# A change to a kernel

A Trainium2 kernel in raw Bass. Each change is traced through the code before it is run; then its result is given, and at the end why.

## The inputs

From the reference program:

~~~python
D_MODEL = 1024
BATCH = 1
SEQ = 256
DEPTH = 2
EXPAND = 2
D_INNER = EXPAND * D_MODEL
N_MEM = 256
EPS = 1e-6
NEG = -1e30
BIG = 1e30
POOL_WINDOWS = (2, 4, 8, 16)
POOL_WIDTH = 3 * D_INNER // 8
POOL_GROUP = POOL_WIDTH // len(POOL_WINDOWS)
RET_HEADS = 4
RET_DK = 128
RET_DV = 192
RET_CHUNK = 128
ROPE_BASE = 10000.0
MEM_HEADS = 4
MEM_DH = 128
MEM_WIDTH = MEM_HEADS * MEM_DH
NSA_HEADS = 12
NSA_KV = 2
NSA_HPG = NSA_HEADS // NSA_KV
NSA_DH = 128
CMP_BLOCK = 32
CMP_STRIDE = 16
CMP_HIDDEN = 256
SLC_BLOCK = 64
SLC_TOPK = 8
WINDOW = 512
NSA_QBLOCK = 32
REL_BUCKETS = 32
REL_MAX_DIST = 128
EVEN_SPLITS = (POOL_WIDTH, RET_HEADS * RET_DK, RET_HEADS * RET_DK, RET_HEADS * RET_DV, MEM_WIDTH, D_INNER)
ODD_SPLITS = (NSA_HEADS * NSA_DH,) + (NSA_KV * NSA_DH,) * 6 + (3 * NSA_HEADS, MEM_WIDTH, D_INNER)
EVEN_COLS = sum(EVEN_SPLITS)
ODD_COLS = sum(ODD_SPLITS)
GRID_W = 64
NA_HEADS = 8
NA_HEAD_DIM = 64
NA_WIN_ROWS = 8
NA_WIN_COLS = 16
MLA_HEADS = 8
MLA_Q_RANK = 384
def setup_inputs(seed=0):
    out = dict(first_inputs(seed))
    for name, value in second_inputs(seed + 1).items():
        if name != "x":
            out[name + "_2"] = value
    return out
def setup_inputs(seed=0):
    import zlib
    import numpy as np
    out = dict(_drawn_inputs(seed))
    spreads = {}
    factors = {'mem_norm_g': 8.0,
     'od_cmp_pe': 3.039,
     'od_cmp_b1': 8.0,
     'norm_mix_2': 7.392,
     'na_rpb_2': 6.171,
     'mla_q_norm_2': 8.0,
     'mla_kv_norm_2': 8.0,
     'norm_moe_2': 3.784,
     'norm_ple_2': 178.154,
     'norm_final_2': 181.211}
    for name, (base, spread) in spreads.items():
        noise = np.random.default_rng([zlib.crc32(name.encode()), seed]).standard_normal(out[name].shape)
        drawn = base * np.exp(spread * noise) if base else spread * noise
        out[name] = __import__('jax').numpy.asarray(drawn.astype(out[name].dtype))
    for name, factor in factors.items():
        out[name] = (out[name] * factor).astype(out[name].dtype)
    return out
~~~

## The kernel

This version passes the check below. Parts that the changes do not touch are left out, as marked.

~~~python
from contextlib import ExitStack
import numpy as np
import concourse.bass as bass
from concourse import mybir
ALU = mybir.AluOpType
ACT = mybir.ActivationFunctionType
F32 = mybir.dt.float32
AX = mybir.AxisListType.X
P = 128
T = 256
TT = T // P
D = 1024
KC = D // P
EPS = 1e-6
NEG = -1e30
RING = 12
SLOT = 2048
RH, RDK, RDV = 4, 128, 192
HALFV = RDV // 2
MH = 4
NH, NKV, HPG = 12, 2, 6
CB, CS, NCMP = 32, 16, 15
BUCKETS = 32
WIN = (2, 4, 8, 16)
PAD = 16
BIASW = 384
LAYERS = 2
NAH, NAD = 8, 64
NADR, NADC = 15, 31
GRIDW = 64
MLH, MLN, MLR, MLV = 8, 64, 32, 64
QR, KVR = 384, 256
NE, CAP = 16, 32
NBIAS = 5 * NADC + GRIDW
GC_MEM, GC_EVEN, GC_ODD, GC_POOL, GC_B1, GC_L = 0, 8, 16, 24, 32, 36
GL = 29
GROWS = GC_L + LAYERS * GL
# ... lines 38 to 41 left out
    def put(name, a):
        a = np.asarray(a, np.float32).reshape(P, -1)
        at[name] = (sum(c.shape[1] for c in cols), a.shape[1])
        cols.append(a)
# ... lines 46 to 80 left out
    def __init__(self, eng, sem):
        self.eng, self.sem, self.base, self.n, self.saved = eng, sem, 0, 0, []
    def link(self, ins):
        self.n += 1
        ins.then_inc(self.sem, 1)
        self.eng.wait_ge(self.sem, self.base + self.n)
    def enter(self, i, stride):
        self.saved.append((self.base, self.n, stride))
        self.base, self.n = self.base + self.n + i * stride, 0
    def leave(self, trips):
        base, n, stride = self.saved.pop()
        assert self.n == stride, ("steps of a loop's body", self.n, stride)
        self.base, self.n = base, n + trips * stride
class Ring:
    def __init__(self):
        self.n, self.extra, self.saved = 0, 0, []
    def next(self):
        n = self.n
        self.n += 1
        return n % RING, n // RING + 1 + self.extra, n
    def enter(self, i, units):
        assert units % RING == 0
        self.saved.append((self.n, self.extra, units))
        self.extra = self.extra + i * (units // RING)
    def leave(self, trips):
        start, extra, units = self.saved.pop()
        assert self.n - start == units, ("units of a loop's body", self.n - start, units)
        self.n, self.extra = start + units * trips, extra
def attention(heads, fill, s="S", t="T", v="V"):
    fill = list(fill)
    take = lambda: [fill.pop(0)] if fill else []
    out = [(s, 0)] + take()
    for h in range(heads):
        if h + 1 < heads:
            out += [(s, h + 1)]
        out += [(t, h)] + take() + [(v, h)]
    return out + fill
def proj(name, *idx):
    return [("proj", name, i) for i in idx]
EVEN = (proj("e_xq", 0, 1) + proj("e_mk", 0, 1) + proj("e_mv", 0, 1)
        + attention(MH, proj("e_gate", 8, 9) + proj("e_rq", 0, 1) + proj("e_rk", 0))
        + proj("e_rk", 1) + proj("e_rv", 0) + [("qkT", i) for i in range(4)] + proj("e_rv", 1, 2)
        + proj("e_za", 0)
        + [("RS", 0)] + proj("e_gate", 4) + [("RS", 1), ("RO", 0)] + proj("e_gate", 5)
        + [("RS", 2), ("RT", 0), ("RO", 1)] + proj("e_gate", 6) + proj("e_za", 1)
        + [("RS", 3), ("RT", 1), ("RO", 2)] + proj("e_gate", 7, 0) + proj("e_za", 2)
        + [("RT", 2), ("RO", 3)] + proj("e_gate", 1) + proj("e_za", 3)
        + [("RT", 3)] + proj("e_gate", 2, 3) + proj("pool", 0, 1, 2, 3) + [("out", 0)])
ODD = (proj("o_xq", 0, 1) + proj("o_mk", 0, 1) + proj("o_mv", 0, 1)
       + attention(MH, proj("o_gate", 6, 7) + proj("o_kc", 0) + proj("o_vc", 0) + proj("o_ks", 0))
       + proj("o_kw", 0) + proj("o_vs", 0) + proj("o_vw", 0) + proj("o_gl", 0) + proj("o_q", 0) + [("cmp", 0)]
       + proj("o_gate", 0)
       + [("NS", 0)] + proj("o_q", 1)
       + [e for h, f in enumerate([("o_gate", 1), ("o_q", 2), ("o_gate", 2), ("o_q", 3), ("o_gate", 3), ("o_q", 4),
                                   ("o_gate", 4), ("o_q", 5), None, ("o_gate", 5), None, None])
          for e in [("NT", h)] + ([("NS", h + 1)] if h + 1 < NH else [])
          + (proj(*f) if f else []) + [("NV", h)]]
       + [("out", 1)])
LATENT_AT = 5
_NA = attention(NAH, proj("ql", 0, 1) + proj("kvl", 0) + proj("kr", 0) + proj("ga", 0, 1, 2, 3))
_ML = attention(MLH, proj("gb", 0, 1, 2, 3) + proj("ya", 0, 1, 2, 3))
LAYER = (proj("naq", 0, 1) + proj("nak", 0, 1) + proj("nav", 0, 1)
         + [(e[0], e[1]) if e[0] != "proj" else e for e in _NA[:-1]] + [("latent", 0)] + _NA[-1:]
         + [("LN", 0)] + proj("wq", 0, 1, 2, 3) + proj("wkv", 0, 1, 2, 3, 4, 5) + [("QT", i) for i in range(4)]
         + [(e[0], e[1] + NAH) if e[0] != "proj" else e for e in _ML]
         + proj("yb", 0, 1, 2, 3) + [("out", 2)])
PLE_A = [("pT", 0)] + proj("pw", 0, 1, 2, 3)
PLE_B = proj("pg", 0, 1, 2, 3)
FIRST_TASKS = [e[1:] for e in EVEN + ODD if e[0] == "proj"]
LAYER_TASKS = [e[1:] for e in LAYER + PLE_A + PLE_B if e[0] == "proj"]
PBANKS = 3
def task_at(l, name, i):
    if l is None:
        k = FIRST_TASKS.index((name, i))
        return k, k % PBANKS, k // PBANKS + 1
    k = LAYER_TASKS.index((name, i))
    b = k % PBANKS
    before = len(range(b, len(FIRST_TASKS), PBANKS))
    per = len(range(b, len(LAYER_TASKS), PBANKS))
    return k, b, before + k // PBANKS + 1 + l * per
OUT_ROWS = {0: [(1536 + 256 * i, P) for i in range(2)] + [(768 + 192 * i, HALFV) for i in range(4)]
# ... lines 162 to 164 left out
OUT_CHUNKS = {0: [16, 18, 8, 10, 12, 14, 0, 2, 4, 6], 1: [12, 14, 0, 2, 4, 6, 8, 10], 2: [0, 2, 4, 6]}
SHARE = {"pool": 4, "wq": 2, "wkv": 3, "ya": 2, "yb": 2, "pw": 2}
def units_of(entry):
    if entry[0] == "proj":
        name, i = entry[1:]
        n = SHARE.get(name, 1)
        return [(name, i // n)] if i % n == 0 else []
    if entry[0] == "out":
        return [("out", entry[1], i) for i in range(len(OUT_ROWS[entry[1]]))]
    if entry[0] == "cmp":
        return [("cmp1", i) for i in range(8)] + [("cmp2", 0)]
    return []
FIRST_UNITS = [u for e in EVEN + ODD for u in units_of(e)]
LAYER_UNITS = [u for e in LAYER for u in units_of(e)]
MOE_UNITS = 12
PLE_UNITS = [u for e in PLE_A + PLE_B for u in units_of(e)]
PER_LAYER = len(LAYER_UNITS) + NE * MOE_UNITS + len(PLE_UNITS)
def build(nc, a, out, at):
    ctx = ExitStack()
    with ctx:
        def sem(name):
            return ctx.enter_context(nc.semaphore(name))
        ring = ctx.enter_context(nc.sbuf_tensor("ring", [P, RING * SLOT], F32))
        WORDS = 28500
        big = ctx.enter_context(nc.sbuf_tensor("big", [P, WORDS], F32))
        banks = [ctx.enter_context(nc.psum_tensor(f"bank{i}", [P, 512], F32)) for i in range(8)]
        scratch = nc.dram_tensor("bias_rows", [NH, 512], F32, kind="Internal").ap()
        bias_tiles = nc.dram_tensor("bias_tiles", [P, NH, BIASW], F32, kind="Internal").ap()
        rpb_rows = nc.dram_tensor("rpb_rows", [LAYERS, P, NAH, NBIAS], F32, kind="Internal").ap()
        top = [0]
        def take(words):
            top[0] += words
            assert top[0] <= WORDS, top[0]
            return top[0] - words
        def view(off, rows, *dims, start=0):
            n = int(np.prod(dims))
            v = big[start:start + rows, off:off + n]
            if len(dims) == 1:
                return v
            names = "abcd"[:len(dims)]
            return v.rearrange(f"p ({' '.join(names)}) -> p {' '.join(names)}",
                               **{c: d for c, d in zip(names, dims)})
        def strided(off, rows, *dims):
            return bass.AP(big, off, [[WORDS, rows]] + [list(d) for d in dims])
# ... lines 209 to 214 left out
        def con(name):
            o, n = at[name]
            return big[:, con_at + o:con_at + o + n]
# ... lines 218 to 230 left out
        G = view(G_at, P, 20, T)
# ... lines 232 to 240 left out
        xq_at = take(3072)
        e_xq, e_mk, e_mv = (view(xq_at + 1024 * i, P, *d) for i, d in enumerate([(4, T), (4, T), (TT, 512)]))
        pooled = view(xq_at, HALFV, 8, T)
        rr_at = take(2048)
# ... lines 245 to 257 left out
        qT = view(qT_at, P, NH, T)
        o_xq, o_mk, o_mv = (view(qT_at + 1024 * i, P, *d) for i, d in enumerate([(4, T), (4, T), (TT, 512)]))
        ksw = view(take(2 * NKV * T), P, 2, NKV, T)
        vsw_at = G_at + 16 * T
# ... lines 262 to 264 left out
        S_W = 528
# ... lines 266 to 278 left out
        na_at = take(3072)
        naq, nak, nav = (view(na_at + 1024 * i, P, *d) for i, d in enumerate([(4, T), (4, T), (TT, 512)]))
        mlT = view(na_at, P, 4, T)
        B_at = take(4096)
        B = view(B_at, P, NAH, TT, T)
        KT, QT = view(B_at, MLN + MLR, MLH, T), view(B_at + 2048, MLN + MLR, MLH, T)
        F_at = take(NAH * NBIAS)
        Fb = view(F_at, P, NAH, NBIAS)
        Q = view(F_at, P, TT, MLH, MLN + MLR)
# ... lines 288 to 326 left out
        sc_done, negmax, exp_done, recip_done = sem("scores_done"), sem("negmax"), sem("exp_done"), sem("recip_done")
        probs_ready, pT_psum, pT_ready, pv_done, pv_read = (
            sem(n) for n in ("probs_ready", "pT_psum", "pT_ready", "pv_done", "pv_read"))
        n_sc, n_read, n_max, n_exp, n_fac, n_probs, n_tp, n_pT, n_pv, n_y = (
            sem("nsa_" + n) for n in ("scores", "scores_read", "max", "exp", "factor", "probs", "pT_psum", "pT", "pv", "y"))
        qkT_psum, qkT_ready = sem("qkT_psum"), sem("qkT_ready")
# ... lines 333 to 353 left out
        def done(eng, ins, s, n):
            ins.then_inc(s, 1)
            eng.wait_ge(s, n)
        waited = sem("waited")
        def stand(eng):
            eng.sem_inc(waited, 1)
        N1, N2 = len(FIRST_TASKS), len(LAYER_TASKS)
        def done_count(l, k):
            return k + 1 if l is None else N1 + k + 1 + l * N2
        def wait_done(eng, l, name, i):
            eng.wait_ge(proj_done, done_count(l, task_at(l, name, i)[0]))
        def wait_evicted(eng, l, name, i):
            _, b, n = task_at(l, name, i)
            eng.wait_ge(evict[b], n)
        def bank_of(l, name, i):
            return banks[task_at(l, name, i)[1]]
        def inc_evicted(ins, l, name, i):
            return ins.then_inc(evict[task_at(l, name, i)[1]], 1)
        def att_at(l, h):
            return h if l is None else 2 * MH + h + l * (NAH + MLH)
        def norm_at(l, j):
            return j if l is None else 4 + j + 3 * l
        def normT_at(l, j):
            return j if l is None else 3 + j + 3 * l
        def out_at(l, j):
            return j if l is None else 2 + l
        def wait_norm_src(eng, l, j):
# ... lines 381 to 390 left out
            if l is not None:
                eng.wait_ge(gl_ready, l + 1 if l is not LAYERS else LAYERS)
        G_OF = {"e_gate": lambda i: (HALFV, 2 * i) if i < 8 else (P, 16 + 2 * (i - 8)),
                "o_gate": lambda i: (P, 2 * i)}
        GATES = [t for t in FIRST_TASKS if t[0] in G_OF]
        block = ctx.enter_context(nc.Block())
        @block.sync
        def _(sp):
# ... lines 399 to 405 left out
            def slot_view(s, rows, *dims):
                v = ring[0:rows, s * SLOT:s * SLOT + int(np.prod(dims))]
                return v.rearrange("p (a b) -> p a b", a=dims[0]) if len(dims) == 2 else \
                    v.rearrange("p (a b c) -> p a b c", a=dims[0], b=dims[1])
            def load(src, rows, *dims):
                s, rnd, n = w.next()
                if n >= RING:
                    sp.wait_ge(begun, n - RING + 2 + (rnd - n // RING - 1) * RING)
                sp.dma_start(slot_view(s, rows, *dims), src).then_inc(units_in[s], 16)
            def tall(m, c0, n):
                load(m[:, c0:c0 + n].rearrange("(k p) c -> p k c", p=P), P, KC, n)
            def wide(m, r0, rows):
                load(m[r0:r0 + 2 * rows, :].rearrange("(k p) c -> p k c", p=rows), rows, 2, D)
# ... lines 419 to 447 left out
            def flat(m, *lead):
                return m.rearrange("l e d f -> (l e d) f") if len(m.shape) == 4 else m.rearrange("l d f -> (l d) f")
            def rows_of(m, l, n, r0, rows, c0, cols):
                return flat(m)[bass.ds(l * n + r0, rows), c0:c0 + cols]
            def tall_l(m, l, n, c0, cols, r0=0, rows=None):
                rows = rows or n
                load(rows_of(m, l, n, r0, rows, c0, cols).rearrange("(k p) c -> p k c", p=P), P, rows // P, cols)
            with sp.Fori(0, LAYERS) as l:
                w.enter(l, PER_LAYER)
                for unit in LAYER_UNITS:
# ... lines 458 to 466 left out
                    elif name == "wkv":
                        tall_l(a["mla_wkv_up_2"], l, KVR, 512 * i, 512)
                    elif name in ("ya", "yb"):
                        tall_l(a["w_na_o_2"] if name == "ya" else a["w_mla_o_2"], l, 512, 512 * i, 512)
                    else:
                        tall_l(a["w_out_2"], l, D, 0, D, OUT_ROWS[2][unit[2]][0], 256)
# ... lines 473 to 496 left out
        def _(pe):
            mm = nc.tensor.matmul
            w = Ring()
            class Unit:
                def __init__(s):
                    s.slot, rnd, _ = w.next()
                    pe.wait_ge(units_in[s.slot], 16 * rnd)
                    s.first = True
                def at(s, rows, *dims):
                    v = ring[0:rows, s.slot * SLOT:s.slot * SLOT + int(np.prod(dims))]
                    return v.rearrange("p (a b) -> p a b", a=dims[0])
                def mark(s, ins):
                    if s.first:
                        ins.then_inc(begun, 1)
                        s.first = False
                    return ins
            unit = [None]
            def tr(dst, src):
                rows = src.shape[0]
                return nc.tensor.transpose(dst, src, ident[0:rows, 0:rows])
            def norm_T(l, j):
                pe.wait_ge(u_ready, 2 * (normT_at(l, j) + 1))
                for b in range(4):
                    for k in range(2 * b, 2 * b + 2):
                        for t in range(TT):
                            ins = tr(banks[4 + b][:, (k % 2) * T + t * P:(k % 2) * T + (t + 1) * P],
                                     u[:, t, k * P:(k + 1) * P])
                    ins.then_inc(uT_psum, 1)
            def wait_uT(l, j):
                pe.wait_ge(uT_ready, 6 * (normT_at(l, j) + 1))
            def feat(bank, wv, width, src, k_n, chunks=2):
                for c in range(chunks):
                    for k in range(k_n):
                        ins = unit[0].mark(mm(bank[0:width, c * T:(c + 1) * T], wv[:, k, c * width:(c + 1) * width],
                                              src[:, k, :], start=k == 0, stop=k == k_n - 1))
                return ins
            def tok(bank, wv, n, src, k_n, c0=0):
                for t in range(TT):
                    for k in range(k_n):
                        ins = unit[0].mark(mm(bank[:, t * T:t * T + n], src[:, k, t * P:(t + 1) * P],
                                              wv[:, k, c0:c0 + n], start=k == 0, stop=k == k_n - 1))
                return ins
            def project(l, name, i):
                k, b, n = task_at(l, name, i)
                if i % SHARE.get(name, 1) == 0:
                    unit[0] = Unit()
                if not isinstance(n, int) or n > 1:
                    pe.wait_ge(evict[b], n - 1)
                bank, U = banks[b], unit[0]
                if name in ("e_mk", "o_mk"):
                    ins = feat(bank, U.at(P, KC, 256), P, memT, KC)
                elif name in ("e_mv", "o_mv"):
                    ins = tok(bank, U.at(P, KC, 256), 256, memT, KC)
                elif name == "e_za" or (name == "e_gate" and i < 8):
                    ins = feat(bank, U.at(P, KC, 2 * HALFV), HALFV, uT, KC)
                elif name in ("e_rq", "e_rk", "e_rv", "o_vs", "o_vw", "nav", "kvl"):
# ... lines 553 to 568 left out
                elif name == "wkv":
# ... lines 570 to 576 left out
                    else:
                        for t in range(TT):
                            for kk in range(2):
                                vals = wv[:, kk, :].rearrange("p (h s) -> p h s", h=4)[:, :, MLN:MLN + MLV]
                                ins = mm(bank[:, t * T:(t + 1) * T].rearrange("p (h s) -> p h s", h=4),
                                         lnkv[:, kk, t * P:(t + 1) * P], vals, start=kk == 0, stop=kk == 1)
                elif name in ("ya", "yb"):
                    src = naT if name == "ya" else mlT
                    if name == "ya" and i == 0:
                        pe.wait_ge(pv_read, att_at(l, NAH - 1) + 1)
                    if name == "yb" and i == 0:
                        pe.wait_ge(pv_read, att_at(l, NAH + MLH - 1) + 1)
                    ins = feat(bank, U.at(P, 4, 512)[:, :, (i % 2) * 256:(i % 2 + 1) * 256], P, src, 4)
                elif name == "pw":
# ... lines 591 to 598 left out
            def scores(l, h, i, kind):
                bank = banks[3 + h % 2]
                if not isinstance(i, int) or i >= 2:
                    pe.wait_ge(exp_done, 2 * (i - 1))
                if kind == "e" and h == 0:
# ... lines 604 to 625 left out
                ins.then_inc(sc_done, 1)
            def probs_T(h, i, src):
                pe.wait_ge(probs_ready, i + 1)
                if not isinstance(i, int) or i >= 2:
                    pe.wait_ge(pT_ready, i - 1)
                for kt in range(TT):
                    for t in range(TT):
                        ins = tr(banks[5 + h % 2][:, kt * T + t * P:kt * T + (t + 1) * P],
                                 src[:, h % 2, t, kt * P:(kt + 1) * P])
                ins.then_inc(pT_psum, 1)
            def values(l, h, i, kind):
                pe.wait_ge(pT_ready, i + 1)
                if not isinstance(i, int) or i >= 2:
                    pe.wait_ge(pv_read, i - 1)
                n, p0 = P, 0
                for kt in range(TT):
                    if kind in "eo":
                        v = (e_mv if kind == "e" else o_mv)[:, kt, h * P:(h + 1) * P]
                        pt = (e_pT if kind == "e" else o_pT)[:, h % 2, kt, :]
                    else:
                        n, p0 = NAD, NAD * (h % 2)
                        hh = h % NAH
                        v = (nav if kind == "na" else mlv)[:, kt, hh * NAD:(hh + 1) * NAD]
                        pt = b_pT[:, h % 2, kt, :]
                    ins = mm(banks[7][p0:p0 + n, (h % 2) * T:(h % 2 + 1) * T], v, pt, start=kt == 0, stop=kt == TT - 1)
                ins.then_inc(pv_done, 1)
            def out_proj(l, j):
                for b in range(PBANKS):
                    tasks = (FIRST_TASKS if l is None else LAYER_TASKS)
                    last = {0: ("pool", 3), 1: ("o_gate", 5), 2: ("yb", 3)}[j]
                    k = tasks.index(last)
                    name, i = tasks[k - (k - b) % PBANKS]
# ... lines 658 to 660 left out
                if j == 1:
                    pe.wait_ge(pv_read, 2 * MH)
                if j == 2:
                    pe.wait_ge(exp_done, 2 * att_at(l, NAH + MLH))
                    pe.wait_ge(merged, 4 * (l + 1))
                src = G
                n = len(OUT_ROWS[j])
                for i, (_, rows) in enumerate(OUT_ROWS[j]):
                    U = Unit()
                    if j == 1 and i >= 2:
                        pe.wait_ge(n_y, 2 * (i - 2) + 2)
                    wv = U.at(rows, 2, D)
                    for kk in range(2):
# ... lines 674 to 690 left out
            for j, plan in enumerate((EVEN, ODD)):
                kind = "eo"[j]
                P_, _ = (e_P, e_pT) if j == 0 else (o_P, o_pT)
# ... lines 694 to 696 left out
                for entry in plan:
# ... lines 698 to 729 left out
                    elif what == "RO":
                        pe.wait_ge(r_att, h + 1)
                        if h == 0:
                            pe.wait_ge(pv_read, MH)
                            for c in range(3):
                                wait_evicted(pe, None, "e_rv", c)
# ... lines 736 to 753 left out
                    elif what == "cmp":
                        pe.wait_ge(exp_done, 4 * MH)
                        pe.wait_ge(pT_ready, 2 * MH)
                        pe.wait_ge(pv_read, 2 * MH)
                        for kv in range(2):
                            pe.wait_ge(c_x, kv + 1)
                            for part in range(4):
                                U = Unit()
# ... lines 762 to 769 left out
                        U = Unit()
# ... lines 771 to 779 left out
                    elif what == "NS":
# ... lines 781 to 785 left out
                        if h % 2 == 0:
                            wait_evicted(pe, None, "o_q", h // 2)
                        if h >= 1:
                            pe.wait_ge(n_read, h)
# ... lines 790 to 797 left out
                        ins.then_inc(n_sc, 1)
                    elif what == "NT":
                        pe.wait_ge(n_probs, h + 1)
                        if h >= 1:
# ... lines 802 to 804 left out
                                ins = tr(banks[5][:, br * T + t * P:br * T + (t + 1) * P], strided(
                                    sx_at + (h % 2) * 2 * S_W + t * S_W + br * T, P, (1, P)))
                        ins.then_inc(n_tp, 1)
                        for br in range(2):
                            tr(banks[6][:, br * P:(br + 1) * P], strided(
                                sx_at + (h % 2) * 2 * S_W + S_W + br * T + P, P, (1, P)))
                        for t in range(TT):
                            ins = tr(banks[6][0:NCMP, T + t * P:T + (t + 1) * P], strided(
                                sx_at + (h % 2) * 2 * S_W + t * S_W + 2 * T, P, (1, NCMP)))
                        ins.then_inc(n_tp, 1)
                    elif what == "NV":
                        pe.wait_ge(n_pT, 3 * (h + 1))
                        if h >= 2:
                            pe.wait_ge(n_y, h - 1)
                        g = h // HPG
                        dst = banks[7][:, (h % 2) * T:(h % 2 + 1) * T]
                        pa = npT[h % 2]
                        mm(dst, vcmp[:, g, :], view(pa + 768, NCMP, T), start=True, stop=False)
                        for br in range(2):
                            mm(dst, vsw[:, br, 0, g * P:(g + 1) * P], view(pa + br * T, P, T), start=False, stop=False)
                        for br in range(2):
                            ins = mm(dst[:, P:T], vsw[:, br, 1, g * P:(g + 1) * P], view(pa + 512 + br * P, P, P),
                                     start=False, stop=br == 1)
                        ins.then_inc(n_pv, 1)
                    elif what == "out":
                        out_proj(None, j)
            with pe.Fori(0, LAYERS) as l:
# ... lines 832 to 896 left out
                with pe.Fori(0, NE) as e:
# ... lines 898 to 909 left out
                    for up in range(2):
                        for part in range(4):
                            U = Unit()
# ... lines 913 to 926 left out
                    for half in range(2):
                        for fb in range(2):
                            U = Unit()
# ... lines 930 to 954 left out
        def _(act):
            A = nc.scalar.activation
# ... lines 957 to 961 left out
            def rows(name, r0, n, off, w=P):
                src = bass.AP(a[name].tensor, off, [[w, n], [1, w]])
                act.dma_start(grow[r0:r0 + n, 0:w], src).then_inc(rows_in, 16)
# ... lines 965 to 986 left out
            def norm_in(l, j, src):
                wait_norm_src(act, l, j)
                A(u[:, 0, :], src[:, 0, :], ACT.Square, accum_out=ss[:, 0:1]).then_inc(norm_ss, 1)
                act.wait_ge(norm_rstd, norm_at(l, j) + 1)
                A(u[:, 0, :], src[:, 0, :], ACT.Copy, scale=rstd[:, 0:1]).then_inc(u_ready, 1)
            def norm_out(l, j, dst, gains):
                for b in (2, 3):
                    act.wait_ge(uT_psum, 4 * normT_at(l, j) + b + 1)
                    for k in (2 * b, 2 * b + 1):
                        A(dst[:, k, :], banks[4 + b][:, (k % 2) * T:(k % 2 + 1) * T], ACT.Copy,
                          scale=gains[:, k:k + 1]).then_inc(uT_ready, 1)
            def copy(dst, src, s):
                return A(dst, src, ACT.Copy).then_inc(s, 1)
            COPY = {
# ... lines 1001 to 1008 left out
                "o_vs": lambda i, b: (vsw[:, 0], b), "o_vw": lambda i, b: (vsw[:, 1], b),
                "o_q": lambda i, b: (qT[:, 2 * i:2 * i + 2, :], b),
                "naq": lambda i, b: (naq[:, 2 * i:2 * i + 2, :], b), "nak": lambda i, b: (nak[:, 2 * i:2 * i + 2, :], b),
                "nav": lambda i, b: (nav[:, :, 256 * i:256 * i + 256], b),
# ... lines 1013 to 1016 left out
            TANH = {"o_gl": lambda i, b: (gts, b[:, :, 0:3 * NH]),
                    "ga": lambda i, b: (G[:, 2 * i:2 * i + 2, :], b),
                    "gb": lambda i, b: (G[:, 8 + 2 * i:10 + 2 * i, :], b)}
            def evacuate(l, name, i):
                bank = bank_of(l, name, i)
                b = bank[:, :].rearrange("p (t c) -> p t c", t=2)
                if name in G_OF:
                    gi = GATES.index((name, i))
                    r = G_OF[name](i)[0]
                    wait_done(act, l, name, i)
                    if gi >= 2:
                        wait_evicted(act, l, *GATES[gi - 2])
                    A(th[0:r, gi % 2], b[0:r], ACT.Tanh, scale=0.5).then_inc(tanh_ready, 1)
                elif name in COPY:
                    wait_done(act, l, name, i)
                    if name == "e_za":
                        act.wait_ge(rows_clear, 3)
                        if i:
                            act.wait_ge(pooled_ready, i)
                    dst, src = COPY[name](i, b)
                    inc_evicted(A(dst, src, ACT.Copy), l, name, i)
                elif name in TANH:
                    wait_done(act, l, name, i)
                    dst, src = TANH[name](i, b)
                    inc_evicted(A(dst, src, ACT.Tanh, scale=0.5), l, name, i)
                elif name == "wq":
                    wait_done(act, l, name, i)
                    dst = Q[:, i % 2, 4 * (i // 2):4 * (i // 2) + 4, :]
                    inc_evicted(A(dst, bank[:, 0:384].rearrange("p (h c) -> p h c", h=4), ACT.Copy), l, name, i)
                elif name == "wkv":
                    wait_done(act, l, name, i)
                    if i % 3 < 2:
                        h0 = 4 * (i // 3) + 2 * (i % 3)
                        ins = A(KT[0:MLN, h0:h0 + 2, :], b[0:MLN], ACT.Copy)
                    else:
                        ins = A(mlv[:, :, 256 * (i // 3):256 * (i // 3) + 256], b, ACT.Copy)
                    inc_evicted(ins, l, name, i)
                elif name == "pg":
                    wait_done(act, l, name, i)
                    if i >= 2:
                        act.wait_ge(x_ple, TT + 4 * l + i - 1)
                    inc_evicted(A(th[:, i % 2], b, ACT.Tanh, scale=0.5), l, name, i)
            def exps(h, i, buf, scale, from_bank):
                act.wait_ge(negmax, i + 1)
                if not isinstance(i, int) or i >= 2:
                    act.wait_ge(pT_psum, i - 1)
                for t in range(TT):
                    src = banks[3 + h % 2][:, t * T:(t + 1) * T] if from_bank else buf[:, h % 2, t, :]
                    A(buf[:, h % 2, t, :], src, ACT.Exp, bias=nbias[:, h % 2, t:t + 1], scale=scale,
                      accum_out=esum[:, h % 2, t:t + 1]).then_inc(exp_done, 1)
            def copy_pT(h, i, dst):
                act.wait_ge(pT_psum, i + 1)
                if not isinstance(i, int) or i >= 2:
                    act.wait_ge(pv_done, i - 1)
                copy(dst[:, h % 2].rearrange("p t c -> p (t c)"), banks[5 + h % 2][:, :], pT_ready)
# ... lines 1072 to 1075 left out
            for j, plan in enumerate((EVEN, ODD)):
# ... lines 1077 to 1082 left out
                for entry in plan:
# ... lines 1084 to 1105 left out
                    elif what == "NS":
                        act.wait_ge(n_max, h + 1)
                        for t in range(TT):
                            base = sx_at + (h % 2) * 2 * S_W + t * S_W
                            for br, (off, n) in enumerate(((2 * T, NCMP), (0, P * (t + 1)), (T, P * (t + 1)))):
                                s_ = view(base + off, P, n)
                                ins = A(s_, s_, ACT.Exp, bias=nnm[:, h % 2, t, br:br + 1],
                                        accum_out=nsum[:, h % 2, t, br:br + 1])
                        ins.then_inc(n_exp, 1)
                    elif what == "NT":
                        act.wait_ge(n_tp, 2 * h + 1)
                        if h >= 2:
# ... lines 1118 to 1125 left out
            with act.Fori(0, LAYERS) as l:
# ... lines 1127 to 1134 left out
                for entry in LAYER:
# ... lines 1136 to 1138 left out
                    elif what == "S":
                        na = h < NAH
                        exps(h, att_at(l, h), b_S, 1.0 if na else (MLN + MLR) ** -0.5, not na)
                    elif what == "T":
                        copy_pT(h, att_at(l, h), b_pT)
# ... lines 1144 to 1172 left out
        def _(dve):
            V = nc.vector
            steps = Steps(dve, v_step)
            def norm_stats(l, j, src):
                wait_norm_src(dve, l, j)
                V.tensor_tensor_reduce(out=u[:, 1, :], in0=src[:, 1, :], in1=src[:, 1, :], scale=1.0, scalar=0.0,
                                       op0=ALU.mult, op1=ALU.add, accum_out=ss[:, 1:2]).then_inc(norm_ss, 1)
                dve.wait_ge(norm_rstd, norm_at(l, j) + 1)
            def norm(l, j, src, dst, gains):
                norm_stats(l, j, src)
                V.tensor_scalar(u[:, 1, :], src[:, 1, :], rstd[:, 1:2], None, ALU.mult).then_inc(u_ready, 1)
                for b in (0, 1):
                    dve.wait_ge(uT_psum, 4 * normT_at(l, j) + b + 1)
                    V.tensor_tensor(dst[:, 2 * b:2 * b + 2, :], banks[4 + b][:, :].rearrange("p (k c) -> p k c", k=2),
                                    gains[:, 2 * b:2 * b + 2].unsqueeze(2).broadcast_to([P, 2, T]),
                                    ALU.mult).then_inc(uT_ready, 1)
                dve.wait_ge(uT_ready, 6 * (normT_at(l, j) + 1))
            def norm_last(l, j, g, signal):
                norm_stats(l, j, x)
                for t in range(TT):
                    V.scalar_tensor_tensor(out=x[:, t, :], in0=x[:, t, :], scalar=rstd[:, t:t + 1], in1=g,
                                           op0=ALU.mult, op1=ALU.mult).then_inc(signal, 1)
                dve.wait_ge(signal, TT)
            def rope_half(o1, o2, x1, x2, cos, sin, signal):
                t4 = [view(rp_at + 128 * n, P, *x1.shape[1:]) if int(np.prod(x1.shape[1:])) == 128 else
                      view(rp_at + 128 * n, P, int(np.prod(x1.shape[1:]))).rearrange(
                          "p (a b c) -> p a b c", a=x1.shape[1], b=x1.shape[2]) for n in range(4)]
                for dst, p, q in zip(t4, (x1, x2, x1, x2), (cos, sin, sin, cos)):
                    steps.link(V.tensor_tensor(dst, p, q, ALU.mult))
                steps.link(V.tensor_tensor(o1, t4[0], t4[1], ALU.subtract))
                V.tensor_tensor(o2, t4[2], t4[3], ALU.add).then_inc(signal, 1)
            def evacuate(l, name, i):
                evacuate_task(l, name, i)
                if name in G_OF or name in ("e_rq", "e_rk", "pool", "ya"):
                    wait_evicted(dve, l, name, i)
            def evacuate_task(l, name, i):
# ... lines 1209 to 1217 left out
                elif name in ("e_rq", "e_rk"):
# ... lines 1219 to 1224 left out
                    h4 = lambda v: v.rearrange("p t (h s) c -> p t h s c", h=2)
                    dst = rr[:, int(name == "e_rk"), :, 256 * i:256 * i + 256].rearrange(
                        "p t (h s c) -> p t h s c", h=2, s=2)
                    cc, ss_ = h4(rot[:, 0]), h4(rot[:, 1])
# ... lines 1229 to 1231 left out
                elif name == "pool":
# ... lines 1233 to 1242 left out
                    inc_evicted(ins, l, name, i)
                elif name in ("ya", "yb"):
                    wait_done(dve, l, name, i)
                    wait_evicted(dve, l, "g" + name[1], i)
# ... lines 1247 to 1254 left out
                elif name == "wq" and i == 3:
                    for c in range(4):
                        wait_evicted(dve, l, "wq", c)
                    for t in range(TT):
                        pe_ = Q[:, t, :, MLN:].rearrange("p h (s o c) -> p h s o c", s=2, o=2)
                        cs, sn = (con(n).rearrange("p (t s c) -> p t s c", t=TT, s=2)[:, t].unsqueeze(1)
                                  .broadcast_to([P, MLH, 2, 8]) for n in ("mcos", "msin"))
                        x1, x2 = pe_[:, :, :, 0, :], pe_[:, :, :, 1, :]
                        rope_half(x1, x2, x1, x2, cs, sn, qrope)
# ... lines 1264 to 1273 left out
            def smax(h, i, scale):
                dve.wait_ge(sc_done, i + 1)
                b = banks[3 + h % 2][:, :].rearrange("p (t c) -> p t c", t=TT)
                steps.link(V.tensor_reduce(nmax[:, h % 2, :], b, AX, ALU.max, negate=True))
                done(dve, V.tensor_scalar(nbias[:, h % 2, :], nmax[:, h % 2, :], scale, None, ALU.mult), negmax, i + 1)
            def recip(h, i):
                dve.wait_ge(exp_done, 2 * (i + 1))
                done(dve, V.reciprocal(rsum[:, h % 2, :], esum[:, h % 2, :]), recip_done, i + 1)
            def add_out(l, j):
                for c in range(4):
                    dve.wait_ge(wout_done, 4 * out_at(l, j) + c + 1)
                    xs = x[:, c // 2, (c % 2) * 512:(c % 2 + 1) * 512]
                    done(dve, V.scalar_tensor_tensor(out=xs, in0=banks[c][:, :], scalar=0.5, in1=xs, op0=ALU.mult,
                                                     op1=ALU.add), x_ready, 4 * out_at(l, j) + c + 1)
# ... lines 1288 to 1292 left out
            dve.wait_ge(setup_sb, 3)
            norm(None, 0, memx, memT, gT[:, GC_MEM:])
            norm(None, 1, x, uT, gT[:, GC_EVEN:])
            for j, plan in enumerate((EVEN, ODD)):
                if j == 1:
                    norm(None, 2, x, uT, gT[:, GC_ODD:])
                for entry in plan:
                    what, h = entry[0], entry[1]
                    if what == "proj":
                        evacuate(None, *entry[1:])
                    elif what == "S":
                        smax(h, h + MH * j, P ** -0.5)
                    elif what == "T":
                        recip(h, h + MH * j)
                    elif what == "V":
                        dve.wait_ge(pv_done, h + MH * j + 1)
                        wait_evicted(dve, None, *(("e_gate", 8 + h // 2) if j == 0 else ("o_gate", 6 + h // 2)))
                        g = G[:, (16 if j == 0 else 12) + h, :]
                        done(dve, V.tensor_tensor(g, banks[7][:, (h % 2) * T:(h % 2 + 1) * T], g, ALU.mult),
                             pv_read, h + MH * j + 1)
                    elif what == "RS":
                        if h == 0:
                            dve.wait_ge(decay_in, 16)
                            dve.wait_ge(qkT_psum, 4)
                        if h >= 2:
# ... lines 1318 to 1376 left out
                                in0=banks[3 + t][:, 0:2 * nk].rearrange("p (b c) -> p b c", b=2), scalar=P ** -0.5,
                                in1=strided(b0 + P - P * t, P, (0, 2), (1, nk)), op0=ALU.mult, op1=ALU.add))
                        cs_ = strided(base + 2 * T, P, (S_W, 2), (1, NCMP))
                        V.scalar_tensor_tensor(
                            out=cs_, in0=banks[3][:, T:T + 2 * NCMP].rearrange("p (b c) -> p b c", b=2),
                            scalar=P ** -0.5, in1=strided(b0 + P + CB - 1, P, (-P, 2), (CS, NCMP)),
                            op0=ALU.mult, op1=ALU.add).then_inc(n_read, 1)
                        dve.wait_ge(n_read, h + 1)
                        for t in range(TT):
                            steps.link(V.tensor_reduce(nnm[:, h % 2, t, 1:3], strided(
                                base + t * S_W, P, (T, 2), (1, P * (t + 1))), AX, ALU.max, negate=True))
                        done(dve, V.tensor_reduce(nnm[:, h % 2, :, 0], cs_, AX, ALU.max, negate=True), n_max, h + 1)
                    elif what == "NT":
                        dve.wait_ge(n_exp, h + 1)
                        steps.link(V.reciprocal(nrs[:, h % 2], nsum[:, h % 2]))
                        done(dve, V.tensor_tensor(nfac[:, h % 2], nrs[:, h % 2],
                                                  gts.rearrange("p t (b h) -> p t b h", h=NH)[:, :, :, h], ALU.mult),
                             n_fac, h + 1)
                    elif what == "NV":
                        dve.wait_ge(n_pv, h + 1)
                        wait_evicted(dve, None, "o_gate", h // 2)
                        done(dve, V.tensor_tensor(G[:, h, :], banks[7][:, (h % 2) * T:(h % 2 + 1) * T], G[:, h, :],
                                                  ALU.mult), n_y, h + 1)
                    elif what == "out":
                        add_out(None, j)
# ... lines 1402 to 1404 left out
            with dve.Fori(0, LAYERS) as l:
# ... lines 1406 to 1408 left out
                for entry in LAYER:
                    what, h = entry[0], entry[1]
                    i = att_at(l, h) if what in "STV" else None
                    if what == "proj":
                        evacuate(l, *entry[1:])
                    elif what == "S" and h < NAH:
                        dve.wait_ge(nabias, NAH * l + h + 1)
                        dve.wait_ge(sc_done, i + 1)
                        dve.wait_ge(pT_psum, i - 1)
                        s_ = b_S[:, h % 2]
                        steps.link(V.scalar_tensor_tensor(
                            out=s_.rearrange("p t c -> p (t c)"), in0=banks[3 + h % 2][:, :], scalar=NAD ** -0.5,
                            in1=B[:, h].rearrange("p t c -> p (t c)"), op0=ALU.mult, op1=ALU.add))
                        done(dve, V.tensor_reduce(nbias[:, h % 2, :], s_, AX, ALU.max, negate=True), negmax, i + 1)
                    elif what == "S":
                        smax(h, i, (MLN + MLR) ** -0.5)
                    elif what == "T":
                        recip(h, i)
                    elif what == "V":
                        dve.wait_ge(pv_done, i + 1)
                        r = slice(NAD * (h % 2), NAD * (h % 2) + NAD)
                        dst = (naT if h < NAH else mlT)[r, (h % NAH) // 2, :]
                        done(dve, V.tensor_copy(dst, banks[7][r, (h % 2) * T:(h % 2 + 1) * T]), pv_read, i + 1)
                    elif what == "latent":
                        for nm, c in (("ql", 0), ("ql", 1), ("kvl", 0), ("kr", 0)):
                            wait_evicted(dve, l, nm, c)
                        for n, (src, wd) in enumerate(((ql, QR), (kvl, KVR))):
                            for t in range(TT):
                                last = V.tensor_tensor_reduce(
# ... lines 1438 to 1448 left out
                        dve.wait_ge(lat_rstd, l + 1)
                        for n, src in enumerate((ql, kvl)):
                            for t in range(TT):
                                V.tensor_scalar(src[:, t, :], src[:, t, :], lrstd[:, 2 * n + t:2 * n + t + 1], None,
                                                ALU.mult).then_inc(lat_ready, 1)
                        dve.wait_ge(lat_ready, 4 * (l + 1))
                    elif what == "LN":
# ... lines 1456 to 1464 left out
                        V.tensor_copy(KT[MLN:MLN + MLR], banks[6][0:MLR, T:2 * T].unsqueeze(1)
                                      .broadcast_to([MLR, MLH, T])).then_inc(ln_ready, 1)
                        dve.wait_ge(ln_ready, 4 * (l + 1))
                    elif what == "out":
# ... lines 1469 to 1528 left out
        def _(pool):
# ... lines 1530 to 1536 left out
            def norm(l, j):
                pool.wait_ge(norm_ss, 2 * (norm_at(l, j) + 1))
                if l is not None:
                    stand(pool)
                steps.link(g.tensor_scalar(ms, ss, 1.0 / D, EPS, ALU.mult, ALU.add))
                g.tensor_tensor(rstd, ms, neghalf[:, 0:2], ALU.pow).then_inc(norm_rstd, 1)
            def normalise(h, i, buf):
                pool.wait_ge(recip_done, i + 1)
                g.tensor_tensor(buf[:, h % 2], buf[:, h % 2], rsum[:, h % 2, :].unsqueeze(2).broadcast_to([P, TT, T]),
                                ALU.mult).then_inc(probs_ready, 1)
            norm(None, 0)
            norm(None, 1)
            for j, plan in enumerate((EVEN, ODD)):
                if j == 1:
                    norm(None, 2)
                for entry in plan:
# ... lines 1553 to 1559 left out
                    elif entry[1:2] == ("e_za",):
# ... lines 1561 to 1572 left out
                        g.tensor_tensor(o, o, zb[0][:, :, PAD:], ALU.subtract).then_inc(pooled_ready, 1)
                    elif what == "NT":
                        pool.wait_ge(n_fac, h + 1)
                        base = sx_at + (h % 2) * 2 * S_W
# ... lines 1577 to 1584 left out
            with pool.Fori(0, LAYERS) as l:
# ... lines 1586 to 1594 left out
                for entry in LAYER:
                    what, h = entry[0], entry[1]
                    if what == "T":
                        normalise(h, att_at(l, h), b_S)
                    elif what == "latent":
                        pool.wait_ge(lat_ss, l + 1)
                        for n, wd in enumerate((QR, KVR)):
                            stand(pool)
                            steps.link(g.tensor_scalar(lms[:, 2 * n:2 * n + 2], lss[:, 2 * n:2 * n + 2], 1.0 / wd, EPS,
# ... lines 1604 to 1617 left out
STEPS_LAYER, POOL_LAYER = 67, 5
_INS = ["x", "mem", "norm_g", "final_g", "mem_norm_g", "rel_bias", "ev_w_in", "ev_pool_w", "ev_pool_scale",
# ... lines 1620 to 1623 left out
def kernel(**inputs):
# ... lines 1625 to 1629 left out
    for name, arr in [(n, inputs[n]) for n in _INS] + [("consts", consts), ("decay", decay), ("hot", hot)]:
        arr = np.ascontiguousarray(arr)
        arrays[f"in_{name}"] = arr
        args[name] = nc.dram_tensor(f"in_{name}", arr.shape, mybir.dt.from_np(arr.dtype), kind="ExternalInput").ap()
    out = nc.dram_tensor("out", (1, T, D), F32, kind="ExternalOutput").ap()
# ... lines 1635 to 1637 left out
~~~

## The check

Each version is built for the chip and then run in the instruction-level simulator with its race detector on. The run must end, and the outputs must be finite and agree with the reference within bounds. A version can fail by a data race, a semaphore race, a deadlock, NaN or inf, wrong values, a read of memory that it has not written, or a refusal by the build. The simulator fills memory that was never written with NaN and refuses most reads of bytes that still belong to an earlier tile.

## Change 1, to the kernel above

~~~diff
--- before.py
+++ after.py
@@ -129,18 +129,17 @@
 ODD = (proj("o_xq", 0, 1) + proj("o_mk", 0, 1) + proj("o_mv", 0, 1)
        + attention(MH, proj("o_gate", 6, 7) + proj("o_kc", 0) + proj("o_vc", 0) + proj("o_ks", 0))
        + proj("o_kw", 0) + proj("o_vs", 0) + proj("o_vw", 0) + proj("o_gl", 0) + proj("o_q", 0) + [("cmp", 0)]
-       + proj("o_gate", 0)
        + [("NS", 0)] + proj("o_q", 1)
-       + [e for h, f in enumerate([("o_gate", 1), ("o_q", 2), ("o_gate", 2), ("o_q", 3), ("o_gate", 3), ("o_q", 4),
-                                   ("o_gate", 4), ("o_q", 5), None, ("o_gate", 5), None, None])
+       + [e for h, f in enumerate([("o_gate", 0), ("o_q", 2), ("o_gate", 1), ("o_q", 3), ("o_gate", 2), ("o_q", 4),
+                                   ("o_gate", 3), ("o_q", 5), ("o_gate", 4), None, ("o_gate", 5), None])
           for e in [("NT", h)] + ([("NS", h + 1)] if h + 1 < NH else [])
           + (proj(*f) if f else []) + [("NV", h)]]
        + [("out", 1)])
 LATENT_AT = 5
 _NA = attention(NAH, proj("ql", 0, 1) + proj("kvl", 0) + proj("kr", 0) + proj("ga", 0, 1, 2, 3))
-_ML = attention(MLH, proj("gb", 0, 1, 2, 3) + proj("ya", 0, 1, 2, 3))
+_ML = attention(MLH, proj("gb", 1, 2, 3) + proj("ya", 0, 1, 2, 3))
 LAYER = (proj("naq", 0, 1) + proj("nak", 0, 1) + proj("nav", 0, 1)
-         + [(e[0], e[1]) if e[0] != "proj" else e for e in _NA[:-1]] + [("latent", 0)] + _NA[-1:]
+         + [(e[0], e[1]) if e[0] != "proj" else e for e in _NA[:-1]] + [("latent", 0)] + proj("gb", 0) + _NA[-1:]
          + [("LN", 0)] + proj("wq", 0, 1, 2, 3) + proj("wkv", 0, 1, 2, 3, 4, 5) + [("QT", i) for i in range(4)]
          + [(e[0], e[1] + NAH) if e[0] != "proj" else e for e in _ML]
          + proj("yb", 0, 1, 2, 3) + [("out", 2)])
@@ -635,8 +634,8 @@
                 ins.then_inc(pT_psum, 1)
             def values(l, h, i, kind):
                 pe.wait_ge(pT_ready, i + 1)
-                if not isinstance(i, int) or i >= 2:
-                    pe.wait_ge(pv_read, i - 1)
+                if not isinstance(i, int) or i >= 1:
+                    pe.wait_ge(pv_read, i)
                 n, p0 = P, 0
                 for kt in range(TT):
                     if kind in "eo":
@@ -814,8 +813,8 @@
                         ins.then_inc(n_tp, 1)
                     elif what == "NV":
                         pe.wait_ge(n_pT, 3 * (h + 1))
-                        if h >= 2:
-                            pe.wait_ge(n_y, h - 1)
+                        if h >= 1:
+                            pe.wait_ge(n_y, h)
                         g = h // HPG
                         dst = banks[7][:, (h % 2) * T:(h % 2 + 1) * T]
                         pa = npT[h % 2]
@@ -1302,7 +1301,6 @@
                         evacuate(None, *entry[1:])
                     elif what == "S":
                         smax(h, h + MH * j, P ** -0.5)
-                    elif what == "T":
                         recip(h, h + MH * j)
                     elif what == "V":
                         dve.wait_ge(pv_done, h + MH * j + 1)
@@ -1386,7 +1384,6 @@
                             steps.link(V.tensor_reduce(nnm[:, h % 2, t, 1:3], strided(
                                 base + t * S_W, P, (T, 2), (1, P * (t + 1))), AX, ALU.max, negate=True))
                         done(dve, V.tensor_reduce(nnm[:, h % 2, :, 0], cs_, AX, ALU.max, negate=True), n_max, h + 1)
-                    elif what == "NT":
                         dve.wait_ge(n_exp, h + 1)
                         steps.link(V.reciprocal(nrs[:, h % 2], nsum[:, h % 2]))
                         done(dve, V.tensor_tensor(nfac[:, h % 2], nrs[:, h % 2],
@@ -1420,9 +1417,9 @@
                             out=s_.rearrange("p t c -> p (t c)"), in0=banks[3 + h % 2][:, :], scalar=NAD ** -0.5,
                             in1=B[:, h].rearrange("p t c -> p (t c)"), op0=ALU.mult, op1=ALU.add))
                         done(dve, V.tensor_reduce(nbias[:, h % 2, :], s_, AX, ALU.max, negate=True), negmax, i + 1)
+                        recip(h, i)
                     elif what == "S":
                         smax(h, i, (MLN + MLR) ** -0.5)
-                    elif what == "T":
                         recip(h, i)
                     elif what == "V":
                         dve.wait_ge(pv_done, i + 1)
~~~

### Trace

1. Hunks in order.
 - `ODD`: `o_gate` 0 leaves its place before `("NS", 0)`, and gates 0 to 5 ride the NT slots of heads 0, 2, 4, 6, 8, 10. It touches FIRST_TASKS, banks 0-2, `evict`, `th`, G[:, 0:12] and ring units.
 - `_ML`/`LAYER`: `gb` 0 moves from the second attention to between `("latent", 0)` and the last V. It touches LAYER_TASKS, G[:, 8:10] and ring units.
 - `values`: the wait becomes `pv_read >= i` (bank 7).
 - `NV` on PE: the wait becomes `n_y >= h` (bank 7).
 - DVE first plans: `recip` joins the S branch (`esum`, `rsum`, `recip_done`).
 - DVE NS: the `nrs`/`nfac` block joins NS and the NT branch goes.
 - DVE layer loop: `recip` sits in both S branches and the T branch goes.

2. Gate order. Does each NV find its gate? DVE runs `wait_evicted(dve, None, "o_gate", h // 2)` at NV(h). Head 0 has the list NT0, NS1, o_gate 0, NV0. NV1 also wants gate 0. Gate 1 comes at slot 2 before NV2, gate 3 at slot 6 before NV6, gate 5 at slot 10 before NV10. Every gate precedes its first NV on PE, ACT and DVE, since all walk the same plan.

3. Queries. For even h, NS(h) on PE runs `wait_evicted(pe, None, "o_q", h // 2)`. NS2 (slot 1) wants o_q 1, which follows NS0. NS4 (slot 3) wants o_q 2 of slot 1. NS10 (slot 9) wants o_q 5 of slot 7. All are earlier on PE.

4. Banks and counts. `task_at` derives bank and count from list position, and both lists keep their length, so `before` and `per` stay. The order among gates stays 6, 7, 0, ..., 5, so `GATES[gi - 2]` names an earlier gate. `out_proj(None, 1)` looks back three from `o_gate` 5; those are now o_q 5, o_gate 4, o_gate 5, one per bank. Its remaining waits are partly left out. `FIRST_UNITS` and `LAYER_UNITS` come from the plans with equal counts, so `units % RING == 0` is unaffected.

5. `recip` in S, first plans: can DVE block ACT? DVE at S(i) now waits `exp_done >= 2 * (i + 1)`. ACT's `exps` waits `negmax >= i + 1`, raised just before by `smax`, and for i >= 2 `pT_psum >= i - 1`.
 - i = 0, 1: no `pT_psum` wait. ACT does S0, gate 8, S1; the gate's `th` needs nothing later from DVE.
 - i = 2: needs T0 on PE, hence `probs_ready` 1, hence pool's `recip_done` 1, given at DVE's S0. PE does T0 and V0 before S2. ACT does `copy_pT(0)` before S2.
 - i = 3: needs T1, fed by recip of S1. PE's V1 stands between T1 and S3, with `pv_read >= 1`, from DVE's V0, which precedes S3 on DVE.
 The chain always leads to earlier DVE work, so there is no cycle.

6. Does the earlier `recip` overwrite `rsum[:, h % 2]` while pool still reads head h-2? `recip(i)` follows `exp_done` of i, whose `exps` waited `pT_psum >= i - 1`; that transpose waited `probs_ready >= i - 1`, raised by the pool multiply that read `rsum`. The same chain covers `esum`: ACT's next write of that half follows `negmax` i+3, which DVE raises only after `done(...)` on recip(i). Ordered.

7. Layer loop. For h = 0, l = 0, i = 8: `nabias`, `sc_done` 9, `pT_psum` 7, then `negmax`, then `recip` waits `exp_done` 18. ACT's exps(8) needs `pT_psum` 7, older work. At h = 7 to 8 the plan does V7, LN, wq, wkv, QT, S8; `smax(8)` then `recip` need only ACT's S8. `att_at` gives i = 8 + h + 16l, so its parity equals h's and the halves match. `recip` uses `done`, not `steps.link`, so 67 links per layer stand.

8. The NS block: `n_exp >= h + 1` now waits inside NS(h). ACT's NS(h) wants `n_max >= h + 1`, raised by the line above. Before it ACT must pass NT(h-1), which wants `n_tp >= 2 * (h - 1) + 1`; PE's NT(h-1) wants `n_probs >= h`; pool wants `n_fac >= h`, raised at DVE's NS(h-1). For h = 1 that is `n_fac` 1 from NS0; for h = 11, `n_fac` 11 from NS10. No circle. Partly left-out lines of PE's and ACT's NT are not judged.

9. Is `nfac[:, h % 2]` overwritten under pool? NS(h) comes after DVE's NV(h-2), which waited `n_pv >= h - 1`; PE's NV(h-2) waited `n_pT >= 3 * (h - 1)`, after `n_tp`, after `n_probs >= h - 1`. Pool has finished with head h-2.

10. `gts` is now read without a preceding `o_gate` 0 evacuation on DVE. Who orders it? ACT writes it at `o_gl` and later raises `n_exp` on the last of six exps. The Trainium skill, on the ScalarE queue, calls it strict FIFO; the same increment already covers all six `accum_out` writes read as `nsum`. The `n_exp` wait therefore comes after the tanh. Whether left-out lines also wait for `o_gl` is not visible.

11. Tightened bank 7 waits. values(i) wants `pv_read >= i`, raised by DVE's V(i-1). DVE's V(i-1) precedes S(i+1) and wants `pv_done` i, in the first plans plus an earlier gate. NV(h) wants `n_y >= h`, from DVE's NV(h-1), which wants `n_pv` h and gate (h-1)//2, evacuated already. At layer V7, i = 15, the wait is `pv_read` 15 from V6, before latent on DVE. With these waits PE no longer writes bank 7 while DVE reads its other half, in line with the PSUM page of the Trainium skill, which guards by bank and quadrant. The start flag clears bits of a half whose group is complete.

12. `gb` 0 early. `_NA` has 8 fills over 9 takes, so `_NA[-1:]` is `("V", 7)` alone. The order is T7, latent, gb 0, V7. PE projects from `uT`, which later `gb` tasks also read. ACT's tanh goes to `G[:, 8:10]`; it needs `proj_done` only. DVE's latent work needs `ql`, `kvl`, `kr`, all earlier tasks, so neither side waits on `gb` 0.

13. Does anything live in G[8:10] between latent and the second attention? `naT` is read by `ya` after all `gb` writes in both orders, so it is not there. `out_proj` 2 reads chunks 0, 2, 4, 6 in pairs. `KT`/`QT` sit at B_at, `Q` at F_at, `mlT` and `nav` at na_at. The offsets of `ql`, `kvl` and their transposes are left out; a clash there cannot be shown. The previous layer's DVE read of `gb` precedes `merged`, which `out_proj` waits on.

14. `_ML` now has 7 fills: gb 1, 2, 3, ya 0 to 3. `ya` 0 waits `pv_read >= att_at(l, NAH - 1) + 1`, met at V7. `yb` 0 waits `gb` 0 by `wait_evicted`, now earlier still.

15. Weighing: no fault found on the printed lines. The riskiest new accesses are the early `nfac` write, closed by `dve.wait_ge(n_pv, h + 1)` of the NV two heads back, and the early `gb` 0 write to G, closed only as far as the layout is printed. A data race or wrong values through an unseen alias of G[8:10] is the residual risk. The forecast is a pass.

Verdict before the run: it passes the check (chance of passing: 77 in 100).

### Result

The version passed the check.

## Why change 1 passed

A near version failed with a data race:

~~~text
PsumBankConflict: PSUM bank conflict (core 0): PE WRITE(bank7) and the earlier DVE READ(bank7) both use PSUM bank 7, partitions 0-31, and nothing orders them: the earlier instruction is DVE instruction #38 and engine PE is only synchronized with DVE instructions through #33.
Prior Instruction I-4701 : DVE TensorTensor wait:S[evicted1]>=3 out=[dt.float32@big_set+12900:[[28500, 128], [1, 256]]] in=[dt.float32@bank7_set:[[512, 128], [1, 256]], dt.float32@big_set+12900:[[28500, 128], [1, 256]]] op=AluOpType.mult  update:S[pv_read]++1
[cut]
~~~

From that version to this one:

~~~diff
--- before.py
+++ after.py
@@ -635,6 +635,6 @@
             def values(l, h, i, kind):
                 pe.wait_ge(pT_ready, i + 1)
-                if not isinstance(i, int) or i >= 2:
-                    pe.wait_ge(pv_read, i - 1)
+                if not isinstance(i, int) or i >= 1:
+                    pe.wait_ge(pv_read, i)
                 n, p0 = P, 0
                 for kt in range(TT):
@@ -814,6 +814,6 @@
                     elif what == "NV":
                         pe.wait_ge(n_pT, 3 * (h + 1))
-                        if h >= 2:
-                            pe.wait_ge(n_y, h - 1)
+                        if h >= 1:
+                            pe.wait_ge(n_y, h)
                         g = h // HPG
                         dst = banks[7][:, (h % 2) * T:(h % 2 + 1) * T]
~~~

The fragile place is bank 7, shared by two heads in column halves. DVE used to run `recip` at T and the `n_fac` block at NT, both after the previous head's V or NV. PE's next write needs `pT_ready` (or `n_pT`), which hangs on that work, so it came after DVE's read of the other half. The change moves both blocks into S and NS, ahead of that read.

`pe.wait_ge(pv_read, i)` and `pe.wait_ge(n_y, h)` restore the order. In the near version PE waited only for `i - 1`. Its message prints a DVE read at bank column 0 waiting `evicted1>=3`: `e_gate` 9 is task 7, bank 1, count 3, so this is V(2). The conflicting write is likely `values` for head 3: it waited for `pv_read` 2, while V(2) raises it to 3. The new line waits for 3.

The rule comes from the message and the PSUM page alike: two engines on one bank and quadrant need an order. That different columns do not help is stated by the page; the message does not print the write's columns. The NV counterpart was not run alone. In the layer loop the heads use `p0` 0 or `NAD`, different quadrants, so that pair would not conflict.

On a chip. No chip run of this version is shown, and a pass in the simulator leaves that open.

The trace in hindsight. The forecast was right. Step 11 decided it, with the correct values and the bank and quadrant rule, but it never says that moving `recip` and the `n_fac` block removed the old order. Step 15 then ranks `nfac` and G[8:10] as riskiest, while the near run shows bank 7 was the exposed place. Step 11's "no longer" is wrong: in the kernel before the change PE's write already came after that read, through `recip` at T and the `n_fac` block at NT, and the new waits only keep that order. Step 7's "need only ACT's S8" is inexact: `smax` waits for PE's `sc_done`, and only `recip` waits for ACT. Step 10's order of tanh before `gts` rests on ScalarE's FIFO queue, which the page does not call completion order. Steps 4, 8 and 13 lean partly on left-out lines. The pass settles the G[8:10] aliasing and `gts` doubts for the simulator only.

To carry over. When work that gates a later PE write moves ahead of a PSUM read on the same engine, check that the write still waits for that read across the whole bank and quadrant, not just its own column half.
